# A change to a kernel

A Trainium2 kernel in Tile. Each change is traced through the code before it is run; then its result is given, and at the end why.

## The inputs

From the reference program:

~~~python
D_MODEL = 1024
BATCH = 1
SEQ = 256
DEPTH = 2
GRID_W = 64
CTX_LEN = 256
LN_EPS = 1e-5
HEAD_DIM = 64
N_HEADS_A = D_MODEL // (2 * HEAD_DIM)
V_DIM = 2 * HEAD_DIM
QK_W = N_HEADS_A * 2 * HEAD_DIM
V_W = N_HEADS_A * V_DIM
ATTN_OUT = V_W
ATTN_SCALE = HEAD_DIM ** -0.5
Q_BLOCK = 128
ROPE_BASE = 10000.0
ROPE_AXIS_PAIRS = HEAD_DIM // 4
CHUNK = 128
SGU_GROUPS = 4
SGU_W = D_MODEL // 2
SGU_GC = SGU_W // SGU_GROUPS
AB_IN = 2 * QK_W + V_W + 2 * SGU_W
AB_OUT = ATTN_OUT + SGU_W
AB_SPLITS = [QK_W, 2 * QK_W, 2 * QK_W + V_W, 2 * QK_W + V_W + SGU_W]
POOL_WINDOWS = (2, 4, 8, 16)
N_POOL_GROUPS = len(POOL_WINDOWS)
POOL_W = D_MODEL
POOL_GC = POOL_W // N_POOL_GROUPS
P_HEADS = 8
N_KEYS = 128
N_EXPERTS = N_KEYS * N_KEYS
P_TOPK = 16
D_KEY = 256
D_KEY_HALF = D_KEY // 2
PEER_BLOCK = 128
kernel_name = 'hybrid_diffattn_sgu_pool_peer_trunk'
_drawn_inputs = setup_inputs
def setup_inputs(seed: int = 0) -> dict:
    key = jax.random.key(seed)
    ks = jax.random.split(key, 24)
    n_even = (DEPTH + 1) // 2
    n_odd = DEPTH // 2
    beta = (8.0 * DEPTH) ** -0.25
    def nrm(k, shape, s):
        return jax.random.normal(k, shape, jnp.float32) * s
    return {
        'x': nrm(ks[0], (BATCH, SEQ, D_MODEL), 1.0),
        'c': nrm(ks[1], (BATCH, D_MODEL), 1.0),
        'ctx': nrm(ks[2], (BATCH, CTX_LEN, D_MODEL), 1.0),
        'c_ctx': nrm(ks[3], (D_MODEL,), 1.0),
        'ada_w': nrm(ks[4], (DEPTH, D_MODEL, 6 * D_MODEL), 0.5 * D_MODEL ** -0.5),
        'ada_b': nrm(ks[5], (DEPTH, 6 * D_MODEL), 0.02),
        'ln_g': 1.0 + nrm(ks[6], (DEPTH, 2, D_MODEL), 0.05),
        'ln_b': nrm(ks[7], (DEPTH, 2, D_MODEL), 0.02),
        'ab_w_in': nrm(ks[8], (n_even, D_MODEL, AB_IN), D_MODEL ** -0.5),
        'ab_w_out': nrm(ks[9], (n_even, AB_OUT, D_MODEL), beta * AB_OUT ** -0.5),
        'diff_lam': nrm(ks[10], (n_even, 4, HEAD_DIM), 0.1),
        'diff_norm_g': 1.0 + nrm(ks[11], (n_even, V_DIM), 0.05),
        'sgu_ln_g': 1.0 + nrm(ks[12], (n_even, SGU_W), 0.05),
        'sgu_ln_b': nrm(ks[13], (n_even, SGU_W), 0.02),
        'sgu_w': nrm(ks[14], (n_even, SGU_GROUPS, CHUNK, CHUNK), CHUNK ** -0.5),
        'sgu_b': 1.0 + nrm(ks[15], (n_even, SGU_GROUPS, CHUNK), 0.1),
        'pool_w_in': nrm(ks[16], (n_odd, D_MODEL, POOL_W), D_MODEL ** -0.5),
        'pool_w_grp': nrm(ks[17], (n_odd, N_POOL_GROUPS, POOL_GC, POOL_GC), POOL_GC ** -0.5),
        'pool_scale': 1.0 + nrm(ks[18], (n_odd, POOL_W), 0.1),
        'pool_w_out': nrm(ks[19], (n_odd, POOL_W, D_MODEL), beta * POOL_W ** -0.5),
        'peer_wq': nrm(ks[20], (DEPTH, D_MODEL, P_HEADS * D_KEY), D_MODEL ** -0.5),
        'peer_keys': nrm(ks[21], (DEPTH, P_HEADS, 2, N_KEYS, D_KEY_HALF), D_KEY_HALF ** -0.5),
        'peer_u': nrm(ks[22], (DEPTH, N_EXPERTS, D_MODEL), D_MODEL ** -0.5),
        'peer_v': nrm(ks[23], (DEPTH, N_EXPERTS, D_MODEL), beta),
    }
def setup_inputs(seed=0):
    import zlib
    import numpy as np
    out = dict(_drawn_inputs(seed))
    spreads = {}
    factors = {'ada_b': 2.857,
     'diff_lam': 5.657,
     'diff_norm_g': 7.875,
     'sgu_ln_g': 25.37,
     'sgu_ln_b': 48.688,
     'sgu_b': 7.365,
     'pool_scale': 5.159}
    for name, (base, spread) in spreads.items():
        noise = np.random.default_rng([zlib.crc32(name.encode()), seed]).standard_normal(out[name].shape)
        drawn = base * np.exp(spread * noise) if base else spread * noise
        out[name] = __import__('jax').numpy.asarray(drawn.astype(out[name].dtype))
    for name, factor in factors.items():
        out[name] = (out[name] * factor).astype(out[name].dtype)
    return out
~~~

## The kernel

This version passes the check below. Parts that the changes do not touch are left out, as marked.

~~~python
import math
from collections import deque
from contextlib import ExitStack
import numpy as np
import concourse.bass as bass
import concourse.tile as tile
from concourse import mybir
from concourse.masks import make_identity
FT = mybir.dt.float32
FR = mybir.dt.float32r
F16 = mybir.dt.float16
I32 = mybir.dt.int32
U32 = mybir.dt.uint32
AF = mybir.ActivationFunctionType
OP = mybir.AluOpType
AX = mybir.AxisListType
PSUM = bass.MemoryType.PSUM
D = 1024
S = 256
NK = 128
ALPHA = 4.0 ** 0.25
EPS = 1e-5
LAM_INIT = 0.8 - 0.6 * math.exp(0.0)
WINDOWS = (2, 4, 8, 16)
RING = 3
EARLY = 3
TAIL = 5
HALVES = (0, 512), (512, 1024)
class Build:
    def __init__(self, tc, a, out):
        self.tc, self.nc, self.a, self.out = tc, tc.nc, a, out
        self.items = []
        self.bg = deque()
        self.next = []
        self.held = self.holds = self.credit = 0
    def item(self, src, run, split=True, budget=2.0, lo="v", after=None, own=None, owned=0, early=False, keep=False):
        self.items.append(dict(src=src, run=run, split=split, budget=budget, lo=lo, after=after, own=own, owned=owned,
                               early=early, keep=keep, hold=self.holds))
# ... lines 39 to 44 stand in the diff
    def split(self, it):
# ... lines 46 to 51 stand in the diff
        eng.tensor_sub(lo, it["raw"], hi.bitcast(FT))
        it["hi"], it["lo_t"] = hi, lo
    def release(self, n=2):
        self.held += 1
        self.ahead(self.now, n)
    def work(self, budget):
        self.credit = min(self.credit + budget, budget)
        while self.bg and self.credit > 0:
            cost, fn = self.bg.popleft()
            fn()
            self.credit -= cost
    def defer(self, fn):
        self.next.append(fn)
    def settle(self):
        fns, self.next = self.next, []
        for f in fns:
            f()
    def drain(self):
        while self.bg or self.next:
            if self.bg:
                self.bg.popleft()[1]()
            self.settle()
    def run_items(self):
        ws = [it for it in self.items if it["src"] is not None]
        for n, it in enumerate(ws):
# ... lines 77 to 82 stand in the diff
                self.loaded += 1
        def ahead(n, most=2):
            for i in range(max(most, n + 1 - self.cut)):
                it = ws[self.cut] if self.cut < len(ws) else None
# ... lines 87 to 93 stand in the diff
                    full = sum(x["split"] and not x["own"] for x in ws[n - 1 if kept else n:self.cut]) >= RING
                else:
                    full = self.cut > n + 2
                if held or not full:
                    load(self.cut + 4)
                if held or full:
                    break
                self.split(it)
                self.cut += 1
        self.ahead = ahead
        for it in self.items:
            if it["src"] is None:
                it["run"]()
                continue
            self.now = it["n"]
            ahead(it["n"])
            if it["split"]:
                it["run"](it["hi"], it["lo_t"])
            else:
                it["run"](it["raw"])
            self.settle()
            if it["after"]:
                it["after"]()
            self.work(it["budget"])
            for k in ("raw", "hi", "lo_t", "run", "after"):
                it.pop(k, None)
    def lo_engine(self, t):
        return "g" if t < 40 else "v"
    def mm3(self, out, s, m, start, stop):
        mm = self.nc.tensor.matmul
        mm(out, s[0], m[0], start=start, stop=False)
        mm(out, s[0], m[1], start=False, stop=False)
        mm(out, s[1], m[0], start=False, stop=stop)
    def parts(self, hi, lo, src):
        self.nc.scalar.activation(hi, src, AF.Copy)
        self.nc.vector.tensor_sub(lo, src, hi.bitcast(FT))
    def pt(self):
        return self.psum.tile([128, 512], FT, name="pt", bufs=4)
    def pa(self):
        return self.psum.tile([128, 512], FT, name="pa", bufs=3)
    def px(self):
        return self.psum.tile([128, 512], FT, name="px", bufs=1)
    def pm(self):
        return self.pt() if self.summed else self.px()
    def rsqrt(self, x, w):
        nc, p = self.nc, self.small
        y, t, r = (p.tile([128, 16], FT, name=n, bufs=2)[:, :w] for n in ("rs_y", "rs_t", "rs_r"))
        nc.vector.tensor_scalar(y.bitcast(I32), x.bitcast(I32), -0.5, 1597463007.0, op0=OP.mult, op1=OP.add)
        for third in (True, False):
            if w == 1:
                nc.vector.scalar_tensor_tensor(r, y, y, x, op0=OP.mult, op1=OP.mult)
            else:
                nc.vector.tensor_mul(r, y, y)
                nc.vector.tensor_mul(r, r, x)
            if not third:
                nc.vector.tensor_scalar(t, r, -0.5, 1.5, op0=OP.mult, op1=OP.add)
            else:
                nc.vector.tensor_scalar(t, r, 0.375, -1.25, op0=OP.mult, op1=OP.add)
                if w == 1:
                    nc.vector.tensor_scalar(t, t, r, 1.875, op0=OP.mult, op1=OP.add)
                else:
                    nc.vector.tensor_mul(t, t, r)
                    nc.vector.tensor_scalar(t, t, 1.875, None, op0=OP.add)
            nc.vector.tensor_mul(y, y, t)
        return y
    def split_v(self, hi, lo, src):
        self.nc.vector.tensor_copy(hi, src)
        self.nc.vector.tensor_sub(lo, src, hi.bitcast(FT))
    def own(self, pool, n):
        return [pool.tile([128, 1024], FR, name=x, bufs=n) for x in ("xhi", "xlo")]
    def htiles(self):
        hi = [self.hpool.tile([128, 4, 256], FR, name="h", bufs=4) for _ in range(2)]
        lo = [self.hpool.tile([128, 4, 256], FR, name="h", bufs=4) for _ in range(2)]
        return hi, lo
    def h(self, k, s=slice(0, 256)):
        return self.hhi[k // 4][:, k % 4, s], self.hlo[k // 4][:, k % 4, s]
    def norm(self, acc, res, grow, t, x, rows=None):
        self.ln = dict(acc=acc, res=res, grow=grow, t=t, x=x, rows=rows)
    def norm_part(self, nb, c):
        nc, ln = self.nc, self.ln
# ... lines 174 to 179 left out
        (nc.vector if nb and c else nc.gpsimd).tensor_tensor(t[:, s], t[:, s], ln["res"][nb][:, s], op=OP.add)
# ... lines 181 to 188 left out
        nc.vector.tensor_scalar(ve, mv[:, 1:2], EPS, None, op0=OP.add)
    def norm_end(self, nb):
# ... lines 191 to 194 left out
        if ln["rows"] and nb:
            g, b = ln["rows"]
            for s in halves:
                nc.vector.scalar_tensor_tensor(t[:, s], t[:, s], mv[:, 0:1], g[:, s], op0=OP.subtract, op1=OP.mult)
                nc.vector.scalar_tensor_tensor(x[:, s], t[:, s], rs, b[:, s], op0=OP.mult, op1=OP.add)
# ... lines 200 to 203 left out
        for c, s in enumerate(halves):
            if nb == 0 or c == 1:
                nc.scalar.activation(x[:, s], t[:, s], AF.Identity, scale=rs, bias=nm)
            else:
                nc.vector.tensor_scalar(x[:, s], t[:, s], mv[:, 0:1], rs, op0=OP.subtract, op1=OP.mult)
            if ln["rows"]:
                for r, op in zip(ln["rows"], (OP.mult, OP.add)):
                    nc.gpsimd.tensor_tensor(x[:, s], x[:, s], r[:, s], op=op)
            yield s
    def to_hT(self, nb, sc, bi, full, late=False):
# ... lines 214 to 218 left out
        for q in range(2):
# ... lines 220 to 224 left out
            for k in range(4):
                kk = 4 * q + k
                if act:
                    nc.scalar.activation(full[q][:, k, s], p[:, 128 * k:128 * k + 128], AF.Identity,
                                         scale=sc[:, kk:kk + 1], bias=bi[:, kk:kk + 1])
                else:
                    nc.vector.tensor_scalar(full[q][:, k, s], p[:, 128 * k:128 * k + 128], sc[:, kk:kk + 1],
                                            bi[:, kk:kk + 1], op0=OP.mult, op1=OP.add)
            hi, lo, x = self.hhi[q][:, :, s], self.hlo[q][:, :, s], full[q][:, :, s]
            if act:
                nc.scalar.activation(hi, x, AF.Copy)
# ... lines 236 to 238 left out
    def hcols(self, l, m, sc, sh):
# ... lines 240 to 243 left out
        nc.vector.scalar_tensor_tensor(s, sc, 1.0, g, op0=OP.add, op1=OP.mult)
        nc.vector.scalar_tensor_tensor(t, sc, 1.0, b, op0=OP.add, op1=OP.mult)
        nc.vector.tensor_add(t, t, sh)
        return s, t
    def rowsum_product(self, acc, w_rows, stat, lo="v", order=None, after=None, half=None, early=False, own=None, owned=0, hold=True):
# ... lines 249 to 251 left out
        depth = min(TAIL, RING + owned)
        tail = []
        def product(i, k, hi, lo_t, nb, cols=HALVES):
            s = again[i, nb] if (i, nb) in again else stat(k, nb)
            again[i, nb] = s
            for part, (x, w) in enumerate(((0, hi), (1, hi), (0, lo_t))):
# ... lines 258 to 260 left out
        for i, k in enumerate(ks):
            def run(hi, lo_t, i=i, k=k):
# ... lines 263 to 265 left out
                x = i, k, hi, lo_t
# ... lines 267 to 276 left out
                elif half is None or i <= last - depth:
# ... lines 278 to 296 left out
            self.item(w_rows[k], run, lo=lo if i < 8 else "v", after=after,
                      own=own if half and i > last - owned else None, owned=owned)
# ... lines 299 to 302 left out
    def ada(self, pool, l, j, kind, dst, ahead=1):
# ... lines 304 to 308 left out
        def step(k):
# ... lines 310 to 314 left out
            else:
                nc.vector.scalar_tensor_tensor(st["acc"], w, c, st["acc"], op0=OP.mult, op1=OP.add)
# ... lines 317 to 331 left out
        def go(i):
            if i < 8:
                load(i)
            elif i == 8 and kind == "row":
# ... lines 336 to 349 left out
    def build(self):
        nc, tc, a = self.nc, self.tc, self.a
        with ExitStack() as es:
# ... lines 353 to 356 left out
            self.stream = es.enter_context(tc.tile_pool(name="stream", bufs=1))
# ... lines 358 to 374 left out
            self.cparts = [c.tile([128, 8, 2], FR, name=f"cparts{i}") for i in range(2)]
# ... lines 376 to 393 left out
    def first(self):
# ... lines 395 to 398 left out
        def start():
            P = st["P"] = px.enter_context(tc.tile_pool(name="first", bufs=1))
            G = st["G"] = pg.enter_context(tc.tile_pool(name="gate", bufs=1, side="right"))
            st["hc"] = [P.tile([128, 4, 256], FR, name=f"hc{q}") for q in range(4)]
# ... lines 403 to 408 left out
            st["wsh"] = G.tile([128, 512], FR, name="wsh")
            st["wsl"] = G.tile([128, 512], FR, name="wsl")
            st["cc"] = P.tile([128, 2, 8, 2], FT, name="mod0")
            st["cat"] = [P.tile([128, 12, 256], FR, name=f"cat{i}") for i in range(2)]
            st["uT"] = G.tile([128, 4, 256], FT, name="uT")
            E = st["E"] = pe.enter_context(tc.tile_pool(name="inputs", bufs=1))
            st["in"] = [E.tile([128, 4, 256], FT, name=f"in{q}") for q in range(4)]
        def small_loads(*names):
            for n in names:
                dst, src = st[n], a[dict(wsT="sgu_wT", lam="diff_lam", ng="diff_norm_g").get(n, n)]
                if n == "lam":
                    dst, src = dst.rearrange("p a b -> p (a b)"), src.rearrange("o a b -> o (a b)").to_broadcast([128, 256])
                elif n[:3] == "sgu":
                    src = src.to_broadcast([128, 512])
                nc.scalar.dma_start(dst, src)
# ... lines 424 to 433 left out
        def lam_exp():
# ... lines 435 to 438 left out
            nc.vector.tensor_scalar(st["nlam"], st["nlam"], -LAM_INIT, None, op0=OP.add)
        self.hook(start)
        for j in range(2):
            for k in range(8):
                def run(hi, lo, j=j, k=k):
# ... lines 444 to 449 left out
                    if k == 7:
                        row = st["G"].tile([2, 1024], FT, name="adrow", bufs=1)
                        for c in range(2):
                            nc.scalar.activation(row[:, 512 * c:512 * c + 512], st["ad"][c][0:2], AF.Copy)
                        if j == 0:
                            self.defer(lambda: self.defer(lambda: self.defer(lambda: columns_of(0, row))))
                        else:
                            columns_of(1, row)
                            nc.vector.tensor_scalar(st["cc"][:, 1], st["cc"][:, 1], 1.0, None, op0=OP.add)
# ... lines 459 to 462 left out
                self.item(a["ada_w"][0, 128 * k:128 * k + 128, 1024 * j:1024 * j + 1024], run,
                          after=(lambda q=k: inputs(0, [q])) if (j, k) in ((1, 0), (1, 1)) else None,
                          own=(lambda: st["E"]) if k % 2 else None, owned=2, early=k % 2)
# ... lines 466 to 475 left out
        def modulated(q):
# ... lines 477 to 481 left out
            for k in range(4):
                kk, o = 4 * (q % 2) + k, q // 2
                sc, sh = st["cc"][:, 1, kk, o:o + 1], st["cc"][:, 0, kk, o:o + 1]
                nc.scalar.activation(hi[:, k], x[:, k], AF.Identity, scale=sc, bias=sh)
                eng = nc.gpsimd if q else nc.vector
                eng.tensor_scalar(y[:, k], x[:, k], sc, sh, op0=OP.mult, op1=OP.add)
# ... lines 488 to 514 left out
        for t in range(4):
            def run(hi, lo, t=t):
# ... lines 517 to 520 left out
                if t == 3:
                    G = st["G"]
                    gv = G.tile([128, 2, 512], FT, name="gvs")
                    st["vh"] = G.tile([128, 2, 512], FR, name="gvh")
                    st["vl"] = G.tile([128, 2, 512], FR, name="gvl")
# ... lines 526 to 531 left out
                    def stats():
# ... lines 533 to 535 left out
                        nc.vector.tensor_scalar(ve, mv[:, :, 1], EPS, None, op0=OP.add)
                        st["gvr"] = self.rsqrt(ve, 2)
                        self.defer(lambda: affine(0))
                    def affine(nb):
                        nc.vector.scalar_tensor_tensor(gv[:, nb], gv[:, nb], mv[:, nb, 0:1], st["sgu_ln_g"],
                                                       op0=OP.subtract, op1=OP.mult)
                        nc.vector.scalar_tensor_tensor(gv[:, nb], gv[:, nb], st["gvr"][:, nb:nb + 1], st["sgu_ln_b"],
                                                       op0=OP.mult, op1=OP.add)
# ... lines 544 to 547 left out
            self.item(w[n], run, after=[lambda: small_loads("sgu_ln_g"), lambda: inputs(1), lambda: small_loads("sgu_ln_b"),
# ... lines 549 to 560 left out
        for t in range(4):
            def run(hi, lo, t=t):
# ... lines 563 to 567 left out
            def after(t=t):
# ... lines 569 to 580 left out
            self.item(w[n], run, after=after)
            n += 1
        def rope(dst, h, p, x):
            T = st["K"]
            sw = T.tile([128, 256], FT, name="rp", bufs=3)
            for r in range(0, 128, 32):
                nc.scalar.activation(sw[r:r + 32], p[r ^ 32:(r ^ 32) + 32], AF.Copy)
# ... lines 588 to 594 left out
        def scores(g, h, nb):
# ... lines 596 to 613 left out
            nc.vector.scalar_tensor_tensor(e[0], e[0], mx[:, 0, 3:4], e[1], op0=OP.mult, op1=OP.add)
            st["e", g, h, nb] = e[0]
        def turn(g, h, nb):
            T = st["T"]
            if nb == 0:
                st["aT", g, h] = [T.tile([128, 4, 256], FR, name=f"aT{i}", bufs=2) for i in range(2)]
            e = st.pop(("e", g, h, nb))
            p = self.pt()
            for b in range(4):
                nc.tensor.transpose(p[:, 128 * b:128 * b + 128], e[:, 128 * b:128 * b + 128], self.ident)
            s = slice(128 * nb, 128 * nb + 128)
            aT = st["aT", g, h]
            self.parts(aT[0][:, :, s], aT[1][:, :, s], p.rearrange("p (a b) -> p a b", a=4))
        def mix(g, h):
            T = st["T"]
            aT = st.pop(("aT", g, h))
            v = st["v", g]
            if h == 0:
                st["sq"] = T.tile([128, 2, 256], FT, name="sq", bufs=2)
                st["og"] = T.tile([128, 2, 256], FT, name="og", bufs=2)
            p = self.pm()
            hs = slice(128 * h, 128 * h + 128)
            for b in range(4):
                self.mm3(p[:, :256], (v[0][:, b, hs], v[1][:, b, hs]), (aT[0][:, b], aT[1][:, b]), b == 0, b == 3)
            nc.scalar.activation(st["sq"][:, h], p[:, :256], AF.Square)
            nc.scalar.activation(st["og"][:, h], p[:, :256], AF.Copy, scale=st["ng8"])
        def rms(g):
            T = st["T"]
            p = self.pt()
            sq, o = st["sq"], st["og"]
            for h in range(2):
                for nb in range(2):
                    nc.tensor.matmul(p[:, 2 * h + nb:2 * h + nb + 1], sq[:, h, 128 * nb:128 * nb + 128], self.ones,
                                     start=True, stop=True)
            ms = T.tile([128, 4], FT, name="ms", bufs=2)
            nc.vector.tensor_scalar(ms, p[:, :4], 1.0 / 128, EPS, op0=OP.mult, op1=OP.add)
            rs = self.rsqrt(ms, 4)
            def rest():
                p = self.pt()
                for j in range(4):
                    nc.tensor.transpose(p[:, 128 * j:128 * j + 128], rs[:, j:j + 1].to_broadcast([128, 128]), self.ident)
                nc.vector.tensor_mul(o, o, p.rearrange("p (a b) -> p a b", a=2))
                self.split_v(st["cat"][0][:, 2 * g:2 * g + 2], st["cat"][1][:, 2 * g:2 * g + 2], o)
            self.defer(rest)
        def unit(u):
            if 2 <= u < 18:
                g, r = divmod(u - 2, 4)
                turn(g, r // 2, r % 2)
            if u >= 4 and u % 2 == 0:
                g, r = divmod(u - 4, 4)
                mix(g, r // 2)
            if u >= 7 and u % 4 == 3:
                rms((u - 7) // 4)
            if u < 16:
                g, r = divmod(u, 4)
                scores(g, r // 2, r % 2)
        def units(n=1):
            for _ in range(n):
                if st["unit"] < 20:
                    unit(st["unit"])
                    st["unit"] += 1
        st["unit"] = 0
        for g in range(4):
            for t in range(2):
                def run(hi, lo, t=t, g=g):
                    p = self.pa()
                    transposed(hi, lo, [(p[:, :256], self.h)])
                    if g and t == 0:
                        self.settle()
                        units()
                    transposed(hi, lo, [(p[:, 256:], hc)])
                    st["p"] = p
                def after(g=g, t=t):
                    if t == 0:
                        T = st["K"]
                        st["k", g] = [T.tile([128, 2, 512], FR, name=f"kT{i}", bufs=2) for i in range(2)]
                        st["q", g] = [T.tile([128, 2, 256], FR, name=f"qT{i}", bufs=2) for i in range(2)]
                    ada_step(2)
                    k = st["k", g]
                    rope(k, t, st["p"][:, :256], 0)
                    self.parts(k[0][:, t, 256:], k[1][:, t, 256:], st["p"][:, 256:])
                    if g and t:
                        units()
                    elif t:
                        lam_exp()
                        for nb in range(2):
# ... lines 700 to 706 stand in the diff
                    st["p"] = self.pa()
                    transposed(hi, lo, [(st["p"][:, :256], self.h)])
# ... lines 709 to 715 stand in the diff
                    if t == 0:
                        st["wv"] = hi, lo
                        return
                    tiles = st.pop("wv"), (hi, lo)
                    v = st["v", g] = [st["T"].tile([128, 4, 256], FR, name=f"v{i}", bufs=2) for i in range(2)]
                    for b in range(4):
                        p = self.pa()[:, :256]
                        s = slice(128 * (b % 2), 128 * (b % 2) + 128)
                        h = self.h if b < 2 else hc
                        for part, (x, y) in enumerate(((0, 0), (1, 0), (0, 1))):
                            for k in range(8):
                                nc.tensor.matmul(p, h(k, s)[x], tiles[k // 4][y][:, 256 * (k % 4):256 * (k % 4) + 256],
                                                 start=part == 0 and k == 0, stop=part == 2 and k == 7)
                        self.parts(v[0][:, b], v[1][:, b], p)
                        if b == 0:
                            self.settle()
                            ada_step()
                        if b == 2 or b == 0 and g:
                            units()
# ... lines 735 to 741 stand in the diff
        st["cols"] = columns
        rows = [a["ab_w_out"][128 * k:128 * k + 128] for k in range(12)]
        def stat(k, nb):
            s = slice(128 * nb, 128 * nb + 128)
            return st["cat"][0][:, k, s], st["cat"][1][:, k, s]
        def half(nb, c):
            self.mixed(nb, c, st, acc, 0, st["hs"], st["hb"], (pl, px))
        order = [8, 9, 10, 11, 0, 1, 2, 3, 4, 5, 6, 7]
        left = iter(order)
        def after():
            ada_step()
            units()
            if next(left) == 3:
                assert st["unit"] == 20 and not self.next and not st["ada"]
                st["cols"]()
                pt_.close()
                L = st["L"] = pl.enter_context(tc.tile_pool(name="late", bufs=1))
                st["res"] = [L.tile([128, 1024], FT, name=f"res{i}") for i in range(2)]
                st["grow"] = L.tile([128, 1024], FT, name="grow")
                for i in range(2):
                    nc.sync.dma_start(st["res"][i], a["x"][128 * i:128 * i + 128])
                nc.sync.dma_start(st["grow"], self.growd[0][0].to_broadcast([128, 1024]))
            elif st.get("L") and st["unit"] == 20:
                st["unit"] = 21
                for r in st["res"]:
                    nc.scalar.activation(r, r, AF.Copy, scale=ALPHA)
        self.rowsum_product(acc, rows, stat, order=order, after=after, half=half,
                            own=lambda: st.get("L"), owned=2)
    def mixed(self, nb, c, st, acc, l, hs, hb, pools):
        nc, L = self.nc, st["L"]
        if (nb, c) == (0, 0):
            t = [L.tile([128, 1024], FT, name=f"rt{i}") for i in range(2)]
            x = [L.tile([128, 1024], FT, name=f"xh{i}") for i in range(2)]
            st["full"] = [L.tile([128, 4, 256], FT, name=f"hfull{i}") for i in range(2)]
            self.norm(acc, st["res"], st["grow"], t, x)
        self.norm_part(nb, c)
        if (nb, c) == (1, 0):
            for _ in self.norm_end(0):
                pass
        if (nb, c) != (1, 1):
            return
        self.to_hT(0, hs, hb, st["full"], late=True)
        for _ in self.norm_end(1):
            pass
        def settle_block():
            self.to_hT(1, hs, hb, st["full"])
            for i in range(2):
                nc.sync.dma_start(self.xhd[l][i], self.ln["x"][i])
            for p in pools:
                p.close()
        self.settle_block = settle_block
    def peer(self, l, then, ready):
        nc, tc, a = self.nc, self.tc, self.a
        st = {}
        pA, pA1, pR, pG, pV, pT = (ExitStack() for _ in range(6))
        acc = []
        def start():
            st["A"] = [pA.enter_context(tc.tile_pool(name="A0", bufs=1)).tile([128, 64, 256], FT, name="A0")]
            st["R"] = pR.enter_context(tc.tile_pool(name="route", bufs=1))
            G = st["G"] = pG.enter_context(tc.tile_pool(name="gmap", bufs=1, side="right"))
            R = st["R"]
            st["topv"] = [R.tile([128, 2, 8, 16], FT, name="topv"),
                          self.px()[:, :256].rearrange("p (a b c) -> p a b c", a=2, b=8)]
            st["topi"] = R.tile([128, 2, 8, 2, 16], U32, name="topi")
            st["best"] = R.tile([128, 2, 8, 16], FT, name="best")
            st["pos"] = R.tile([128, 2, 8, 16], U32, name="pos")
            st["i1d"] = G.tile([128, 256, 2], F16, name="i1d")
            st["i2d"] = G.tile([128, 256, 2], F16, name="i2d")
            st["gd"] = [G.tile([128, 256, 2], F16, name=f"gd{i}") for i in range(2)]
            st.update(chunks=0, done=0, ch=0, hot=[], maps=[])
        self.hook(lambda: self.settle_block())
        self.hook(start)
        def tile_mm(out, hi, lo):
            mm = nc.tensor.matmul
            for k in range(8):
                cs = slice(128 * k, 128 * k + 128)
                hh, hl = self.h(k)
                mm(out, hi[:, cs], hh, start=k == 0, stop=False)
                mm(out, hi[:, cs], hl, start=False, stop=False)
            for k in range(8):
                cs = slice(128 * k, 128 * k + 128)
                mm(out, lo[:, cs], self.h(k)[0], start=False, stop=k == 7)
        def query(h, p):
            R = st["R"]
            q = [R.tile([128, 2, 256], FR, name=f"q{i}", bufs=3) for i in range(2)]
            self.parts(q[0], q[1], p.rearrange("p (a b) -> p a b", a=2))
            st["q", h] = q
        def score(h):
# ... lines 830 to 837 left out
            nc.scalar.activation(sc, p.rearrange("p (a b c) -> p a b c", a=2, b=2), AF.Copy)
# ... lines 839 to 843 left out
        def top16(v, i, src):
            nc.vector.max(v[:, 0:8], src)
            nc.vector.max_index(i[:, 0:8], v[:, 0:8], src)
            nc.vector.match_replace(src, v[:, 0:8], src, -3.0e38)
            nc.vector.max(v[:, 8:16], src)
            nc.vector.max_index(i[:, 8:16], v[:, 8:16], src)
        def top(h, nb, x):
            top16(st["topv"][x][:, nb, h], st["topi"][:, nb, h, x], st["s", h][:, nb, x])
        def pairs(h, nb):
# ... lines 853 to 856 left out
            nc.vector.tensor_scalar(cd[:, 0:16], w, v[:, 0:1], None, op0=OP.add)
            nc.vector.tensor_tensor(cd[:, 16:72].rearrange("p (a b) -> p a b", b=8), v[:, 1:8][:, :, None].to_broadcast([128, 7, 8]),
                                    w[:, 0:8][:, None, :].to_broadcast([128, 7, 8]), op=OP.add)
            nc.vector.tensor_tensor(cd[:, 72:80], v[:, 8:16], w[:, 0:1].to_broadcast([128, 8]), op=OP.add)
            top16(st["best"][:, nb, h], st["pos"][:, nb, h], cd)
        def decode_a():
# ... lines 863 to 872 left out
            nc.vector.tensor_scalar(t, r, 8.0, -1.0, op0=OP.min, op1=OP.add)
# ... lines 874 to 884 left out
        def lookup(nb, x):
# ... lines 886 to 894 left out
            nc.vector.tensor_reduce(st["idx"][:, x, nb], o, axis=AX.X, op=OP.add)
# ... lines 896 to 903 left out
        def gates_c():
            b = st["best"].rearrange("p a b c -> p (a b) c")
            sm = st["R"].tile([128, 16], FT, name="gsm")
            nc.vector.tensor_reduce(sm, b, axis=AX.X, op=OP.add)
# ... lines 908 to 951 left out
        def apply_map(ch, p):
# ... lines 953 to 955 left out
            for i in range(2):
# ... lines 957 to 960 left out
                if e < 64:
                    nc.scalar.activation(x[:, e:], y[:, e:], AF.Copy, scale=1.0 / 4096)
            st["chunks"] = ch + 1
        def key_tiles(j):
            def run(raw):
                x = raw.rearrange("p (h c k) -> p h c k", h=4, c=2)
                hs = slice(4 * j, 4 * j + 4)
                if j == 0:
                    st["keys"] = [st["R"].tile([128, 8, 2, 128], FR, name=f"keys{i}") for i in range(2)]
                self.parts(st["keys"][0][:, hs], st["keys"][1][:, hs], x)
            self.item(a["keysT"][l, j], run, split=False)
        for j in range(16):
            if j in (1, 2):
                key_tiles(j - 1)
            def run(hi, lo, j=j):
# ... lines 976 to 978 left out
            def after(j=j):
# ... lines 980 to 983 left out
            self.item(a["wq"][l, j], run, after=after, budget=2.4, lo="g")
# ... lines 985 to 1017 left out
        for t in range(128):
            def run(hi, lo, t=t):
# ... lines 1020 to 1024 left out
            def after(t=t):
# ... lines 1026 to 1031 left out
            self.item(a["uT"][l, t], run, after=after, budget=2.4, lo=self.lo_engine(t))
        def middle():
# ... lines 1034 to 1039 left out
            V = st["V"] = pV.enter_context(tc.tile_pool(name="vphase", bufs=1, side="right"))
# ... lines 1041 to 1046 left out
        def gate_tiles(g):
            n = 1 if g < 0 else 4
            tag = "h0" if g < 0 else "h"
            w = [self.hpool.tile([128, n, 256], FR, name=tag, bufs=2 if g < 0 else 4) for _ in range(2)]
# ... lines 1051 to 1053 left out
        def residual(i):
# ... lines 1055 to 1063 left out
            x, op = (("ln_g", OP.mult), ("ln_b", OP.add))[i - 1]
# ... lines 1065 to 1085 left out
        def half(nb, c):
            if (nb, c) == (0, 0):
                V = st["V"]
                st["ts"] = [V.tile([128, 1024], FT, name="aw", bufs=3), V.tile([128, 1024], FT, name="aacc", bufs=1)]
            then(nb, c, acc, st["xa"], st["row"], st["ts"], st["V"], (pT, pA, pV))
        self.rowsum_product(acc, rows, stat, order=[*range(64, 128), *range(64)], half=half, own=lambda: st.get("T"), owned=TAIL, hold=False)
# ... lines 1092 to 1094 left out
    def second_start(self, st, nb, c, acc, xa, row, ts, V, pools):
# ... lines 1096 to 1108 left out
        full = [V.tile([128, 4, 256], FT, name="aw", bufs=3) for i in range(2)]
        self.to_hT(0, *st["hs"], full)
        for _ in self.norm_end(1):
            pass
        self.settle_block = lambda: self.second_rest(st, ts, full, pools)
    def second_rest(self, st, ts, full, pools):
        nc, a, P = self.nc, self.a, st["L"]
        self.to_hT(1, *st["hs"], full)
# ... lines 1117 to 1123 left out
        for i in range(2):
            nc.gpsimd.tensor_tensor(st["res"][i], ts[i], rows[0], op=OP.mult)
            nc.gpsimd.tensor_tensor(st["res"][i], st["res"][i], rows[1], op=OP.add)
        st["grow"] = P.tile([128, 1024], FT, name="grow")
        nc.scalar.dma_start(st["grow"], self.growd[1][0].to_broadcast([128, 1024]))
        st["z"] = [self.own(P, TAIL) for nb in range(2)]
        st["m"] = [P.tile([128, 8, 256], FR, name=f"m{i}") for i in range(2)]
        st["y"] = [P.tile([128, 8, 256], FR, name=f"y{i}") for i in range(2)]
        st["yf"] = P.tile([128, 8, 256], FT, name="yf")
        pools[2].close()
    def second(self, st):
# ... lines 1135 to 1144 left out
        for nb in range(2):
            def run(hi, lo, nb=nb):
# ... lines 1147 to 1150 left out
                for g in range(4):
                    p = self.pt()
                    ws = slice(256 * g, 256 * g + 256)
                    for j in range(2):
                        cb = 2 * g + j
                        cs = slice(128 * cb, 128 * cb + 128)
                        for b in range(2):
                            self.mm3(p[:, 256 * j:256 * j + 256], (st["z"][b][0][:, cs], st["z"][b][1][:, cs]),
                                     (st["pm"][b][0][:, ws], st["pm"][b][1][:, ws]), b == 0, b == 1)
                    self.parts(st["m"][0][:, 2 * g:2 * g + 2], st["m"][1][:, 2 * g:2 * g + 2], p.rearrange("p (a b) -> p a b", a=2))
                self.release(1)
            self.item(a["pool_m"][nb], run)
        for t in range(2):
            def run(hi, lo, t=t):
                for gg in range(2):
# ... lines 1166 to 1172 left out
                    for e in range(2):
                        k = 2 * g + e
                        nc.scalar.activation(st["yf"][:, k], p[:, 256 * e:256 * e + 256], AF.Copy, scale=self.pscale[:, k:k + 1])
                    self.parts(st["y"][0][:, 2 * g:2 * g + 2], st["y"][1][:, 2 * g:2 * g + 2], st["yf"][:, 2 * g:2 * g + 2])
            self.item(a["pool_w_grp"][t], run)
# ... lines 1178 to 1184 left out
        self.rowsum_product(acc, rows, stat, half=half, own=lambda: st.get("L"), owned=TAIL)
# ... lines 1186 to 1267 left out
~~~

## The check

Each version is built for the chip and then run in the instruction-level simulator with its race detector on. The run must end, and the outputs must be finite and agree with the reference within bounds. A version can fail by a data race, a semaphore race, a deadlock, NaN or inf, wrong values, a read of memory that it has not written, or a refusal by the build. The simulator fills memory that was never written with NaN and refuses most reads of bytes that still belong to an earlier tile. Tile gives a tile its slot at its first write; tiles of one tag take their slots in the order in which the code first writes them, while other ready work may be reordered; a deadlock over slots is found when the kernel is built.

## Change 1, to the kernel above

~~~diff
--- before.py
+++ after.py
@@ -39,6 +39,11 @@
     def hook(self, fn):
         self.items.append(dict(src=None, run=fn))
     def load(self, it):
+        if it["lo"] == "d":
+            self.flip = not self.flip
+            it["hi"] = self.stream.tile([128, 1024], FR, name=("hi", "lo")[self.flip], bufs=RING)
+            self.nc.gpsimd.dma_start(it["hi"], it["src"])
+            return
         pool, tag, n = (it["own"](), "xraw", 3) if it["early"] else (self.stream, "raw", 4)
         it["raw"] = pool.tile([128, 1024], FT, name=tag, bufs=n)
         self.nc.sync.dma_start(it["raw"], it["src"])
@@ -46,6 +51,12 @@
         if not it["split"]:
             return
         nc = self.nc
+        if it["lo"] == "d":
+            lo = self.stream.tile([128, 1024], FT, name="raw", bufs=4).bitcast(FR)
+            nc.scalar.activation(lo, it["hi"].bitcast(FT), AF.Copy, scale=-1.0)
+            nc.gpsimd.dma_start(lo.bitcast(FT), it["src"], accum_op=OP.add)
+            it["lo_t"] = lo
+            return
         hi, lo = self.own(it["own"](), it["owned"]) if it["own"] else [self.stream.tile([128, 1024], FR, name=x, bufs=RING) for x in ("hi", "lo")]
         nc.scalar.activation(hi, it["raw"], AF.Copy)
         eng = nc.vector if it["lo"] == "v" else nc.gpsimd
@@ -77,6 +88,7 @@
             it["n"] = n
         self.cut = self.loaded = 0
         self.summed = False
+        self.flip = False
         def load(n):
             while self.loaded < min(n, len(ws)):
                 self.load(ws[self.loaded])
@@ -87,7 +99,10 @@
                 if it is None:
                     break
                 held = it["hold"] > self.held
-                if it["own"]:
+                if it["lo"] == "d":
+                    kept = n and ws[n - 1]["keep"]
+                    full = self.cut > n + 3 - kept
+                elif it["own"]:
                     full = self.cut > n + (3 if it["early"] else 5) or not it["own"]()
                 elif it["split"]:
                     kept = n and ws[n - 1]["keep"]
@@ -700,7 +715,7 @@
                             spatial(nb)
                         pg.close()
                         st["T"] = pt_.enter_context(tc.tile_pool(name="attn", bufs=1))
-                self.item(w[n], run, after=after)
+                self.item(w[n], run, after=after, lo="d")
                 n += 1
             for t in range(2):
                 def run(hi, lo):
@@ -709,7 +724,7 @@
                 def after(g=g, t=t):
                     ada_step()
                     rope(st["q", g], t, st["p"][:, :256], 1)
-                self.item(w[n], run, after=after)
+                self.item(w[n], run, after=after, lo="d")
                 n += 1
             for t in range(2):
                 def run(hi, lo, t=t, g=g):
@@ -735,7 +750,7 @@
                 def after(g=g, t=t):
                     if t:
                         ada_step()
-                self.item(w[n], run, after=after, keep=t == 0)
+                self.item(w[n], run, after=after, keep=t == 0, lo="d")
                 n += 1
         def columns():
             st["hs"], st["hb"] = self.hcols(0, 0, self.adac[:, 0, 4], self.adac[:, 0, 3])
~~~

### Trace

1. The hunks in order.
   - `load`: for `lo == "d"`, flips `self.flip`, takes a [128,1024] FR tile under tag "lo" or "hi" (`bufs=RING`, 3) and fills it by a gpsimd DMA from `it["src"]`.
   - `split`: takes a "raw" tile (4 slots) viewed as FR, writes -hi with ScalarE, then a gpsimd DMA adds the source into its FT view.
   - `run_items`: sets `self.flip = False`.
   - `ahead`: adds a limit `self.cut > n + 3 - kept` for "d" items.
   - Three `self.item` calls (k, q, v of each of four groups, 24 items) gain `lo="d"`; the second-to-last of each group's six has `keep`.

2. Operands. `dma_start(it["hi"], it["src"])` goes from an FT source to an FR destination. The Trainium skill's DMA page says a float32r destination always casts and that casting belongs to the gpsimd path, so the issuer is right. `accum_op=OP.add` is also limited to gpsimd, which issues it. Its destination is `lo.bitcast(FT)` and its source FT, so no cast is mixed in. ScalarE reads and writes SBUF. Legal engine by engine.

3. Arithmetic. hi = round(w). ScalarE writes -hi into an FR view; hi already has FR precision, so nothing is lost. The add gives w - hi, the same quantity as the old `tensor_sub(lo, it["raw"], hi.bitcast(FT))`. The old result was rounded to FR on write; the new one is stored as FT and read as FR by the matmul. A remainder about 2^-12 of w loses at most a similar fraction of itself, about the size of the scheme's dropped lo·lo term. The values hold.
   Could the builder refuse an FR matmul operand last written through an FT view? The tile is written as FR first, and no printed rule says that the later write is refused. This remains a residual risk.

4. Order between the two writes. The accumulate reads its destination and writes it later, and the skill warns of another access to those bytes in between. The writers are the ScalarE copy before it and nothing else until the matmul reads. All go through one tile, so the write-after-write and read-after-write edges are tracked and the semaphores generated. The earlier hi DMA is ordered through ScalarE's read. No pair is left unordered.

5. Keys. `it["raw"]` is absent for "d" items. The main loop reads `it["hi"], it["lo_t"]` because `split` is true, and the cleanup is `it.pop(k, None)`. `it["early"]` is not reached because of the return. Shapes are [128,1024], as `tiles[k // 4][y][:, 256 * (k % 4):...]` needs. Closed.

6. Steady state. With current item n, a split is allowed while cut <= n+3, so remainders n..n+3 are live: four "raw" slots. At cut = n+3, `load(self.cut + 4)` reaches item n+6, making seven hi tiles for six slots. Is that a cycle? Item n+6 shares its tag with n and waits only for n's matmuls, whose two operands already have slots. The scheduler issues other ready work meanwhile. No cycle.
   With a kept item n-1, the limit becomes cut > n+2: remainders n-1..n+2, four again. At the kept item itself, n..n+3 are split, and the next call finds cut = n'+3, which is full. Both v items already have tiles, so the run proceeds.

7. Entry, first "d" index s. Loads of s, s+1, s+2 precede the splits of s-3, s-2, s-1. Flip starts False, so s takes "lo", s+1 "hi", s+2 "lo".
   - "lo" order: s, s-3, s-2, s+2, s-1, s+4.
   - "hi" order: s-3, s+1, s-2, s-1, s+3.
   Could s-1 starve? In "lo", s, s-3 and s-2 hold three slots; s+2 takes s-3's when that item has run; s-1 takes s-2's. Items s-2 and s-1 come from `self.item(w[n], run, after=after)` without `keep`, so s-2 releases at its own run. Slots come from a free pool, so s+2 need not have s's slot. Then s-1 runs, s runs, and s+4 follows. Their `run` bodies are partly left out, but each has its own weights. Resolves.

8. Exit, first `ab_w_out` row e; e-2 is kept until e-1 runs. Rows take "raw" at load, "d" items at split. "raw" order: e-4, row e, e-3, row e+1, e-2, row e+2, e-1, row e+3.
   After e-4 and e-3 have run, the slots hold row e, row e+1, e-2, row e+2, and e-1 still needs one. Since e-2 cannot release before e-1 runs, a row must free its slot. Row e frees it once split, which needs one "hi" and one "lo". The last loaded pair e-2 and e-1 holds one slot in each tag; the earlier ones are gone, so two are free in each. For cut = e at n = e-2, the test counts two split items, below RING, so the split of e exists and depends on nothing of e-1. As ready work it may go ahead of e-1's stalled copy. Row e's "raw" frees, e-1 obtains it and the chain continues. This is the tightest point: it closes on that reordering.

9. Later rows. The last two rows use `own=lambda: st.get("L")` as before, and the row test counts "d" items through `x["split"]`. All "d" loads use the persistent `stream` pool, so no closing pool holds the new tiles. No new tag or slot is added, hence no space growth. `summed`, PSUM tags and matmul flags are untouched.

10. Weighing. No certain fault came out. The riskiest new access is the remainder of e-1 in "raw" behind three prefetched rows and a kept tile; row e's split, with free "hi" and "lo" slots, closes it. The second risk is a builder rule about FR operands written by an FT accumulate, which no printed line supports. The forecast is that the version passes, with a refusal by the build or a slot deadlock as the likeliest alternatives.

Verdict before the run: it passes the check (chance of passing: 63 in 100).

### Result

The version deadlocked.

~~~text
DeadlockException: Deadlock detected!
Tile raw_2358 (needed by I-2359, InstActivation from kernel.py::56) is waiting for a slot of tag 'raw' (without tag= or offset=, a tile's tag is its name) of pool 'stream' (bufs=4); all of that tag's slots are held by raw_2144, raw_2244, raw_2246, raw_2356.
If the tiles on a line above must be live at the same time, raise bufs= for their tag or give some of them another tag.
  line 1280, in kernel: program(nc, arrays)
  line 1273, in program: with tile.TileContext(nc) as tc:
~~~

## Why change 1 failed

Another version passed the same check. Against the failing version:

~~~diff
--- before.py
+++ after.py
@@ -54,7 +54,7 @@
         if it["lo"] == "d":
             lo = self.stream.tile([128, 1024], FT, name="raw", bufs=4).bitcast(FR)
             nc.scalar.activation(lo, it["hi"].bitcast(FT), AF.Copy, scale=-1.0)
-            nc.gpsimd.dma_start(lo.bitcast(FT), it["src"], accum_op=OP.add)
+            nc.gpsimd.dma_start(lo, it["src"], accum_op=OP.add)
             it["lo_t"] = lo
             return
         hi, lo = self.own(it["own"](), it["owned"]) if it["own"] else [self.stream.tile([128, 1024], FR, name=x, bufs=RING) for x in ("hi", "lo")]
@@ -91,6 +91,8 @@
         self.flip = False
         def load(n):
             while self.loaded < min(n, len(ws)):
+                if self.cut < self.loaded and (ws[self.loaded]["lo"] == "d") != (ws[self.cut]["lo"] == "d"):
+                    break
                 self.load(ws[self.loaded])
                 self.loaded += 1
         def ahead(n, most=2):
~~~

The message names a "raw" tile needed by an InstActivation. In the changed code, that is the remainder made by `nc.scalar.activation(lo, it["hi"].bitcast(FT), AF.Copy, scale=-1.0)`.

Call the first `ab_w_out` row e. Rows take "raw" when loaded, through `load(self.cut + 4)`, while "d" items take it when split. `ahead` at e-6, e-5 and e-4 therefore writes row e then e-3, row e+1 then e-2, row e+2 then e-1.

The ids fit. raw_2244/raw_2246 and raw_2356/raw_2358 are each a load followed by a remainder. The holders are likely row e (raw_2144), row e+1, e-2 and row e+2, with e-1 waiting as raw_2358. By then e-3 has released its slot.

Item e-2 is kept until e-1's run, which needs raw_2358. The rows free their slots only through splits written after I-2359. The message shows that no such split got through. It does not say why; likely `nc.scalar.activation(hi, it["raw"], AF.Copy)` stands behind I-2359 on ScalarE.

The repair's test `(ws[self.loaded]["lo"] == "d") != (ws[self.cut]["lo"] == "d")` stops a load from crossing into the other kind while splits are outstanding. Row e is loaded only once `cut` reaches e, after e-1's remainder. That cures the cycle.

On a chip. The build stops while the instructions are being ordered, so no program exists and nothing reaches a chip.

The trace in hindsight. Step 8 reached the exact state in the message: rows e, e+1 and e+2 plus e-2 hold "raw", and e-1 waits. It then closed it with "As ready work it may go ahead of e-1's stalled copy."

That treated a reordering as guaranteed. The step checked that row e's split had free "hi" and "lo" slots. It did not check that the split also starts with a ScalarE instruction, written after the stalled ScalarE copy.

The printed order shows this. `ahead` at e-4 writes e-1's copy, at e-3 the row test is full with three split items, and only at e-2 is row e split. Once e-4 and e-3 have run, as step 8 allowed, that order leaves four holders, none freed by anything written before I-2359.

Step 10 repeated the assumption as what closes that risk, though it did name a slot deadlock among the likeliest alternatives. Its other risk, an FR operand written through an FT accumulate, is not addressed by the message.

To carry over. When a change makes one tag serve both tiles taken at load and tiles taken at a later split, list the first writes in code order across the boundary between the two kinds. Where an engine issues in written order, as under `tc.manual_schedule`, require every needed release to come from work that neither stands behind the waiting instruction on its engine nor depends on it, not from a later instruction that would have to be reordered ahead.
